# A change to a kernel

A Trainium2 kernel in raw Bass. Each change is traced through the code before it is run; then its result is given, and at the end why.

## The inputs

From the reference program:

~~~python
D_MODEL = 1024
BATCH = 1
SEQ = 1024
DEPTH = 1
ATT_HEADS = 16
ATT_KV_HEADS = 4
ATT_HEAD_DIM = D_MODEL // ATT_HEADS
ATT_WIDTH = ATT_HEADS * ATT_HEAD_DIM
ATT_KV_WIDTH = ATT_KV_HEADS * ATT_HEAD_DIM
WINDOW = 128
BLOCK = WINDOW
ROPE_THETA = 10000.0
M_HEADS = 4
M_HEAD_DIM = D_MODEL // M_HEADS
M_WIDTH = M_HEADS * M_HEAD_DIM
M_CHUNK = 64
CONV_WIDTH = 4
EPS = 1e-6
POS_OFFSET_MAX = 1024
IN_SPLITS = (ATT_WIDTH, ATT_KV_WIDTH, ATT_KV_WIDTH, ATT_WIDTH,
             M_WIDTH, M_WIDTH, M_WIDTH, M_WIDTH, M_WIDTH,
             M_HEADS, M_HEADS,
             D_MODEL, D_MODEL)
IN_WIDTH = sum(IN_SPLITS)
kernel_name = 'hybrid_swa_sink_mlstm_gated_adaln'
_drawn_inputs = setup_inputs
def setup_inputs(seed: int = 0) -> dict:
    key = jax.random.key(seed)
    ks = jax.random.split(key, 20)
    D = D_MODEL
    nrm = lambda k, shape, fan_in: jax.random.normal(k, shape, jnp.float32) * (fan_in ** -0.5)
    x = jax.random.normal(ks[0], (BATCH, SEQ, D), jnp.float32)
    c = jax.random.normal(ks[1], (BATCH, D), jnp.float32)
    offset = jax.random.randint(ks[2], (BATCH, 1), 0, POS_OFFSET_MAX, dtype=jnp.int32)
    positions = (offset + jnp.arange(SEQ, dtype=jnp.int32)[None, :]).astype(jnp.int32)
    w_ada = nrm(ks[3], (DEPTH, D, 3 * D), D)
    b_ada = 0.01 * jax.random.normal(ks[4], (DEPTH, 3 * D), jnp.float32)
    norm_w = 1.0 + 0.02 * jax.random.normal(ks[5], (DEPTH, D), jnp.float32)
    w_in = nrm(ks[6], (DEPTH, D, IN_WIDTH), D)
    b_i = 0.1 * jax.random.normal(ks[7], (DEPTH, M_HEADS), jnp.float32)
    b_f = jnp.linspace(3.0, 6.0, M_HEADS, dtype=jnp.float32)[None, :] + 0.1 * jax.random.normal(ks[8], (DEPTH, M_HEADS), jnp.float32)
    b_if = jnp.concatenate([b_i, b_f], axis=-1)
    att_sinks = 0.5 * jax.random.normal(ks[9], (DEPTH, ATT_HEADS), jnp.float32)
    conv_q = nrm(ks[10], (DEPTH, CONV_WIDTH, M_WIDTH), CONV_WIDTH)
    conv_k = nrm(ks[11], (DEPTH, CONV_WIDTH, M_WIDTH), CONV_WIDTH)
    m_norm_w = 1.0 + 0.02 * jax.random.normal(ks[12], (DEPTH, M_WIDTH), jnp.float32)
    w_att_branch = nrm(ks[13], (DEPTH, ATT_WIDTH, D), ATT_WIDTH)
    w_m_branch = nrm(ks[14], (DEPTH, M_WIDTH, D), M_WIDTH)
    w_out = nrm(ks[15], (DEPTH, D, D), D)
    final_norm_w = 1.0 + 0.02 * jax.random.normal(ks[16], (D,), jnp.float32)
    return {'x': x, 'c': c, 'positions': positions, 'w_ada': w_ada, 'b_ada': b_ada, 'norm_w': norm_w,
            'w_in': w_in, 'b_if': b_if, 'att_sinks': att_sinks, 'conv_q': conv_q, 'conv_k': conv_k,
            'm_norm_w': m_norm_w, 'w_att_branch': w_att_branch, 'w_m_branch': w_m_branch,
            'w_out': w_out, 'final_norm_w': final_norm_w}
def setup_inputs(seed=0):
    import zlib
    import numpy as np
    out = dict(_drawn_inputs(seed))
    spreads = {}
    factors = {'b_ada': 8.0,
     'norm_w': 7.333,
     'att_sinks': 200.0,
     'conv_q': 2.944,
     'conv_k': 2.836,
     'm_norm_w': 130.304,
     'final_norm_w': 24.875}
    for name, (base, spread) in spreads.items():
        noise = np.random.default_rng([zlib.crc32(name.encode()), seed]).standard_normal(out[name].shape)
        drawn = base * np.exp(spread * noise) if base else spread * noise
        out[name] = __import__('jax').numpy.asarray(drawn.astype(out[name].dtype))
    for name, factor in factors.items():
        out[name] = (out[name] * factor).astype(out[name].dtype)
    return out
~~~

## The kernel

This version passes the check below. Parts that the changes do not touch are left out, as marked.

~~~python
from contextlib import ExitStack
import numpy as np
import concourse.bass as bass
from concourse import mybir
F32 = mybir.dt.float32
F32R = mybir.dt.float32r
BF16 = mybir.dt.bfloat16
I32 = mybir.dt.int32
ALU = mybir.AluOpType
ACT = mybir.ActivationFunctionType
AX = mybir.AxisListType
P = 128
D = 1024
S = 1024
KT = D // P
NB = S // P
HALF = 512
HD = 64
# ... lines 19 to 27 left out
(AQ, AK, AV, AZ, MQ, MK, MVC, MO, MZ, MI, MF, GA, GM) = np.cumsum(
    [0, 1024, 256, 256, 1024, 1024, 1024, 1024, 1024, 1024, 4, 4, 1024]).tolist()
V_C, V_NW, V_SH, V_SC, V_CQ, V_CK, V_MN, V_N = 0, 8, 16, 24, 32, 64, 96, 104
TWO_PI = 6.283185307179586
PI_A = 6.25
PI_B = 0.033203125
PI_C = TWO_PI - PI_A - PI_B
PI_C1 = float(np.float32(round(PI_C * 2 ** 24) / 2 ** 24))
PI_C2 = PI_C - PI_C1
# ... lines 37 to 43 stand in the diff
def before(table, phase, slot=None):
    total = 0
    for name, n in table.items():
        if name == phase:
            return total
        total += n if slot is None else n[slot]
# ... lines 50 to 53 left out
    C_UNITS.append(("mv", _u))
C_UNITS += [("mo", 0), ("mo", 1), ("mo", 2), ("mo", 3)]
C_LOADS = [(MQ, 0, 0), (MQ + P, 1, 0), (MK, 2, 0), (MK + P, 3, 0), (MZ, 4, 0),
# ... lines 57 to 63 stand in the diff
def build(nc, x, c, positions, w_ada, b_ada, norm_w, w_in, b_if, att_sinks, conv_q, conv_k,
          m_norm_w, w_att, w_m, w_out, final_norm_w, inv_freq, out, row_pack, merged_dram):
    with ExitStack() as ctx:
# ... lines 67 to 69 left out
        def sem(name):
            return ctx.enter_context(nc.semaphore(name))
        def counter(name, start=1):
            s = sem(name)
            counters.append((s, start))
            return s
        def after(eng, s, n):
            eng.wait_ge(s, n + 1)
        ident = sb("ident", [P, P])
        ones = sb("ones", [P, P])
        causal = sb("causal", [P, P])
        vec_rows = sb("vec_rows", [V_N, P])
        vecs = sb("vecs", [P, V_N])
        silu_c = sb("silu_c", [P, KT])
        pos_i = sb("pos_i", [NB, P], I32)
        pos_f = sb("pos_f", [NB, P])
        pos_col = sb("pos_col", [P, NB])
        freq = sb("freq", [P, HD // 2])
# ... lines 88 to 124 left out
        def place(name, shape, dt, offset):
            at[name] = offset
            return nc.alloc_sbuf_tensor_at(name, shape, dt, offset=base + offset)
        K32 = KT * S * 4
        HT, RAW = 0, 2 * K32
        WHI, WLO = RAW + 5 * 4096, RAW + 10 * 4096
        YO = WLO + 5 * 4096
        SCR = YO + K32
        X = SCR + K32
        h_hi = place("h_hi", [P, KT, S], F32R, HT)
        h_lo = place("h_lo", [P, KT, S], F32R, HT + K32)
        raw = place("raw", [P, 5, KT, P], F32, RAW)
        w_hi = place("w_hi", [P, 5, KT, P], F32R, WHI)
        w_lo = place("w_lo", [P, 5, KT, P], F32R, WLO)
# ... lines 139 to 142 left out
        x_in = place("x_in", [P, NB, D], F32, YO)
        xnt = place("xnt", [P, KT, S], F32, SCR)
        cos = place("cos", [P, NB, HD // 2], F32, X)
        sin = place("sin", [P, NB, HD // 2], F32, X + 1024)
        later = place("later", [P, P], BF16, X + 2048)
        turned_old = place("turned_old", [P, P], BF16, X + 2304)
# ... lines 149 to 154 stand in the diff
        row_if, row_e, row_logf, row_b, row_m, row_c = (
            place(name, [P, S], F32, YO + 8192 + 4096 * n)
            for n, name in enumerate(("row_if", "row_e", "row_logf", "row_b", "row_m", "row_c")))
        row_all = place("row_all", [P, S], F32, X + 3072)
        row_keep = row_e
        roped = place("roped", [P, 2, 6, 2, 32], F32, X + 7168)
        ident_r = place("ident_r", [P, P], F32R, X + 10240)
        rot_c = place("rot_c", [P, 10, 32], F32, X + 11264)
        rot_s = place("rot_s", [P, 10, 32], F32, X + 12544)
        q_parts = place("q_parts", [P, 2, 4, 2, HD], F32R, SCR)
# ... lines 165 to 202 left out
        pp = ctx.enter_context(nc.psum_tensor("pp", [P, 8, HALF], F32))
        def bank(b):
            return pp[:, b, :]
        vec_loaded, pos_loaded, small_loaded, gate_row_loaded, dec_loaded = (
            sem("vec_loaded"), sem("pos_loaded"), sem("small_loaded"), sem("gate_row_loaded"), sem("dec_loaded"))
        x_loaded = [sem(f"x_loaded{n}") for n in range(4)]
        mod_loaded = [sem(f"mod_loaded{n}") for n in range(2 * PAIRS)]
        slot_loaded = [sem(f"slot_loaded{s}") for s in range(5)]
        w_gate_loaded = [sem(f"w_gate_loaded{n}") for n in range(2)]
        mix_loaded = [sem(f"mix_loaded{n}") for n in range(2)]
        res_loaded = x_loaded + [sem(f"res_loaded{n}") for n in range(4, NB)]
        fin_loaded = sem("fin_loaded")
        row_stored, out_stored = sem("row_stored"), sem("out_stored")
        mix_stored = [counter(f"mix_stored{n}", 16) for n in range(2)]
        slot_hi = [counter(f"slot_hi{s}") for s in range(5)]
        slot_split = [counter(f"slot_split{s}") for s in range(5)]
        slot_free = [counter(f"slot_free{s}") for s in range(5)]
        bank_full = [counter(f"bank_full{b}") for b in range(2)]
        bank_free = [counter(f"bank_free{b}") for b in range(2)]
        consts_zeroed, consts_ready, gate_slot_zeroed = sem("consts_zeroed"), sem("consts_ready"), sem("gate_slot_zeroed")
        pos_converted, vecs_turned, pos_turned, vecs_ready = sem("pos_converted"), sem("vecs_turned"), sem("pos_turned"), sem("vecs_ready")
        angle_step, sin_ready, half_sin, rope_ready = sem("angle_step"), sem("sin_ready"), sem("half_sin"), sem("rope_ready")
# ... lines 225 to 231 stand in the diff
        x_mod_ready, h_hi_ready, h_lo_ready = sem("x_mod_ready"), sem("h_hi_ready"), sem("h_lo_ready")
        gates_full, gates_out, ident_r_ready = sem("gates_full"), sem("gates_out"), sem("ident_r_ready")
        row_step, row_act, rows_turned, cols_step = sem("row_step"), sem("row_act"), sem("rows_turned"), sem("cols_step")
# ... lines 235 to 243 left out
        y_hi_ready, y_hi_late, y_lo_ready, mix_ready = sem("y_hi_ready"), sem("y_hi_late"), sem("y_lo_ready"), counter("mix_ready")
# ... lines 245 to 256 left out
        y2_hi_ready, y2_lo_ready = sem("y2_hi_ready"), sem("y2_lo_ready")
        merged_ready, g_hi_ready, g_lo_ready = (
            counter("merged_ready"), counter("g_hi_ready"), counter("g_lo_ready"))
        gate_bias_added, gate_spread, gate_ready = sem("gate_bias_added"), sem("gate_spread"), sem("gate_ready")
        res_added, res_squared, o_step, o_rms_done, out_ready = (
            sem("res_added"), sem("res_squared"), sem("o_step"), sem("o_rms_done"), sem("out_ready"))
        def unit(phase, per, i, e):
            return e % 2, before(BANK_USES, phase) + per * i + e // 2
        def use(phase, s, n):
            return before(SLOT_USES, phase, s) + n
# ... lines 267 to 275 left out
        w_in_v = w_in.rearrange("(k p) c -> p k c", p=P)
# ... lines 277 to 280 left out
        x_v = x.rearrange("(n p) d -> p n d", p=P)
        out_v = out.rearrange("(n p) d -> p n d", p=P)
        merged_v = merged_dram.rearrange("(k p) t -> p k t", p=P)
# ... lines 284 to 312 stand in the diff
            def load(src, s, uses):
                after(sp, slot_split[s], uses)
                sp.dma_start(raw[:, s, :, :], src).then_inc(slot_loaded[s], 16)
            for s in range(3, 5):
                load(w_in_v[:, :, AZ + (s - 3) * P:AZ + (s - 2) * P], s, use("A", s, 0))
            with sp.Fori(1, KVH, 1) as i:
                for s in range(2):
                    src = w_in_v[:, :, bass.ds(sp.snap(AQ + s * P + i * 256), P)]
                    load(src, s, use("A", s, 0) + i)
                src_k = w_in_v[:, :, bass.ds(sp.snap(AK + i * HD), HD)]
                src_v = w_in_v[:, :, bass.ds(sp.snap(AV + i * HD), HD)]
                after(sp, slot_split[2], use("A", 2, 0) + i)
                sp.dma_start(raw[:, 2, :, 0:HD], src_k).then_inc(slot_loaded[2], 16)
                sp.dma_start(raw[:, 2, :, HD:P], src_v).then_inc(slot_loaded[2], 16)
# ... lines 327 to 329 left out
            with sp.Fori(0, 4, 1) as i:
                for k in range(2):
# ... lines 332 to 334 left out
                    sp.dma_start(raw[:, 2 * k, :, :], src).then_inc(slot_loaded[2 * k], 16)
                    sp.dma_start(raw[:, 2 * k + 1, :, :], src_w).then_inc(slot_loaded[2 * k + 1], 16)
# ... lines 337 to 358 left out
            sp.dma_start(fin_w[:, :], final_norm_w[None, :].broadcast_to([P, D])).then_inc(fin_loaded, 16)
# ... lines 360 to 371 left out
        def _(pool):
            pool.memset(ident[:, :], 0.0).then_inc(consts_zeroed, 1)
            pool.memset(ones[:, :], 1.0).then_inc(consts_zeroed, 1)
            pool.wait_ge(consts_zeroed, 2)
            pool.affine_select(out=ident[:, :], in_=ident[:, :], compare_op=ALU.not_equal, fill=1.0, base=0,
# ... lines 377 to 383 stand in the diff
            for n in range(NB):
                pool.wait_ge(x_ms_ready, n + 1)
                pool.tensor_tensor(x_rstd[:, n:n + 1], x_ssq[:, n:n + 1], neg_half[:, n:n + 1], ALU.pow).then_inc(x_rstd_ready, 1)
# ... lines 387 to 395 left out
            def split(s, uses, loads, hi=None, lo=None):
                if hi is None:
                    after(pool, slot_free[s], uses)
                hi = w_hi[:, s, :, :] if hi is None else hi
                lo = w_lo[:, s, :, :] if lo is None else lo
                pool.wait_ge(slot_loaded[s], 16 * loads)
                parts = [slice(q * KT // 4, (q + 1) * KT // 4) for q in range(4)]
                for q in parts:
                    ins = pool.tensor_tensor(hi[:, q, :], raw[:, s, q, :], one[:, q, :], ALU.mult)
                ins.then_inc(slot_hi[s], 1)
                after(pool, slot_hi[s], uses + 1)
                for q in parts:
                    ins = pool.tensor_tensor(lo[:, q, :], raw[:, s, q, :], hi[:, q, :].bitcast(F32), ALU.subtract)
# ... lines 409 to 422 stand in the diff
            with pool.Fori(1, KVH, 1) as i:
                for s in range(5):
                    per = 2 if s == 2 else 1
                    split(s, use("A", s, 0) + i, loads("A", s, per) + per * i)
            for s in range(4):
                split(s, use("B", s, 0), loads("B", s, 1))
            after(pool, att_gated, 2 * KVH)
            for k in range(KT):
                pool.tensor_tensor(y_hi[:, k, HALF:S], y[:, k, HALF:S], ones[:, 0:1].broadcast_to([P, HALF]), ALU.mult).then_inc(y_hi_late, 1)
# ... lines 432 to 434 left out
            with pool.Fori(0, MH, 1) as i:
                for n, (_, s, k) in enumerate(C_LOADS):
                    split(s, use("C", s, k) + 2 * i, loads("C", s, k + 1) + 2 * i)
                    if n == C_MASK_AFTER - 1:
                        pool.wait_ge(dec_loaded, 16 * (i + 1))
                        d = dec[:, 0:S].rearrange("p (n t) -> p n t", n=NB)
                        pool.tensor_tensor(d, d, causal[:, None, :].broadcast_to([P, NB, P]), ALU.add).then_inc(mask_added, 1)
# ... lines 442 to 452 left out
        def _(pe):
            def passes(o, lhs, rhs, k, first, last):
                (lh, ll), (rh, rl) = lhs, rhs
                pe.matmul(o, lh, rh, start=first, stop=False)
                pe.matmul(o, lh, rl, start=False, stop=False)
                return pe.matmul(o, ll, rh, start=False, stop=last)
            def feature_unit(phase, per, i, e, s, half, src_hi, src_lo, ready=None):
# ... lines 460 to 467 left out
                ins.then_inc(bank_full[b], 1)
            def token_unit(phase, per, i, e, blk, wh, wl, n_slots):
                b, n = unit(phase, per, i, e)
                after(pe, bank_free[b], n)
                t = slice(blk * P, (blk + 1) * P)
                o = bank(b)[:, 0:n_slots * P].rearrange("p (s c) -> p s c", s=n_slots)
                for k in range(KT):
                    ins = passes(o, (h_hi[:, k, t], h_lo[:, k, t]), (wh[:, :, k, :], wl[:, :, k, :]), k, k == 0, k == KT - 1)
                ins.then_inc(bank_full[b], 1)
# ... lines 477 to 504 stand in the diff
            def turn_mod(f):
                pe.wait_ge(shift_row_out, f + 1)
                pe.wait_ge(scale_row_out, f + 1)
# ... lines 508 to 511 left out
                    pe.wait_ge(mod_row_zeroed, 1)
                for j in range(2):
                    ins = pe.transpose(bank(2)[:, j * P:(j + 1) * P], mod_row[:, j * P:(j + 1) * P], ident[:, :])
                ins.then_inc(mod_turned, 1)
# ... lines 516 to 522 stand in the diff
                        ins = pe.matmul(pp[0:GATE_COLS, 6 + half, :], w[:, 4, k, 0:GATE_COLS],
                                        h[:, k, half * HALF:(half + 1) * HALF], start=first and k == 0, stop=last and k == KT - 1,
# ... lines 525 to 538 stand in the diff
            for q in range(8, 12):
                turn_x(q)
            turn_mod(0)
            for q in range(12, 16):
                turn_x(q)
# ... lines 544 to 558 stand in the diff
                pe.transpose(bank(6)[:, 0:P], roped[:, m % 2, 4:6, :, :], ident[:, :])
            def turn_q(i, m):
                after(pe, q_lo_ready, NB * i + m + 1)
# ... lines 562 to 584 left out
            def weigh_v(i, m):
# ... lines 586 to 588 left out
                for odd in range(2):
                    for old in range(1 if m == 0 else 0, 2):
                        ins = pe.matmul(pp[odd * HD:(odd + 1) * HD, 7, 0:2 * P], v_tok[:, m - 1 + old, :],
                                        prob_t[:, old, odd * 2 * P:(odd + 1) * 2 * P],
                                        start=(old == (1 if m == 0 else 0)), stop=(old == 1), skip_group_check=True)
# ... lines 594 to 601 stand in the diff
                                after(pe, slot_split[s], use("A", s, 1) + i)
                        token_unit("A", 6, i, u, u, w_hi[:, 0:3], w_lo[:, 0:3], 3)
                    else:
                        s = 3 + (u - NB) // 2
                        if u % 2 == 0:
                            after(pe, slot_split[s], use("A", s, 1) + i)
                        feature_unit("A", 6, i, u, s, u % 2, h_hi, h_lo)
                    if u == 0 and before_head is not None:
                        weigh_v(before_head, NB - 1)
# ... lines 611 to 710 left out
            for half in range(2):
# ... lines 712 to 717 left out
                for n in range(NB):
# ... lines 719 to 723 left out
                    t = slice(n * P, (n + 1) * P)
                    for k in range(KT):
                        ins = passes(o, (g_hi[:, k, t], g_lo[:, k, t]), (wh[:, :, k, :], wl[:, :, k, :]), k, k == 0, k == KT - 1)
                    ins.then_inc(bank_full[b], 1)
        @block.scalar
        def _(act):
            def full(phase, per, i, e):
# ... lines 731 to 736 stand in the diff
            for n in range(NB):
                act.wait_ge(x_loaded[n // 2], 16)
                if n:
                    act.wait_ge(x_squared, n)
                act.activation(junk, x_in[:, n, :], ACT.Square, scale=D ** -0.5, accum_out=x_ssq[:, n:n + 1]).then_inc(x_squared, 1)
            def shift_row(f):
                act.wait_ge(mod_rows_full, f + 1)
                act.wait_ge(mod_row_zeroed, 1)
# ... lines 745 to 751 stand in the diff
                act.activation(xnt[:, q % 8, q // 8 * HALF:(q // 8 + 1) * HALF], bank(4 + q % 4), ACT.Copy).then_inc(x_evac, 1)
            for f in range(PAIRS):
                if f:
                    shift_row(f)
# ... lines 756 to 765 stand in the diff
                if n == 0:
                    act.wait_ge(gates_full, 1)
                    act.wait_ge(small_loaded, 16 * 3)
                    for half in range(2):
                        t = slice(half * HALF, (half + 1) * HALF)
# ... lines 771 to 786 left out
            def q_high(i, m):
# ... lines 788 to 790 left out
                act.activation(q_parts[:, m % 2, :, 0, :], roped[:, m % 2, 0:4, :, :].rearrange("p h a d -> p h (a d)"), ACT.Copy).then_inc(q_hi_ready, 1)
            def copy_qk(i, m):
                after(act, qk_turned, NB * i + m + 1)
                after(act, scores_full, NB * i + m)
                act.activation(q_t[:, :, :], bank(2).rearrange("p (g t) -> p g t", g=4), ACT.Copy).then_inc(qk_copied, 1)
                act.activation(k_hi[:, m * P:(m + 1) * P], bank(6)[:, 0:P], ACT.Copy).then_inc(qk_copied, 1)
# ... lines 797 to 803 left out
            def copy_att(i, m):
                after(act, att_full, NB * i + m + 1)
                dst = y[:, bass.ds(2 * i, 2), m * P:(m + 1) * P]
                act.activation(dst, bank(7)[:, 0:2 * P].rearrange("p (a t) -> p a t", a=2), ACT.Copy).then_inc(att_copied, 1)
            def attend(i, first):
                for u in range(14):
# ... lines 810 to 819 left out
                    if 9 <= u <= 12:
# ... lines 821 to 826 left out
                        act.activation(silu_az[:, (e - NB) // 2, half * HALF:(half + 1) * HALF], bank(b), ACT.Silu).then_inc(bank_free[b], 1)
# ... lines 828 to 833 left out
            for k in range(KT):
                act.activation(y_hi[:, k, 0:HALF], y[:, k, 0:HALF], ACT.Copy).then_inc(y_hi_ready, 1)
# ... lines 836 to 853 left out
            with act.Fori(0, MH, 1) as i:
                after(act, head_set, i + 1)
                for e, (kind, n) in enumerate(C_UNITS):
# ... lines 857 to 862 left out
                    if kind in ("mq", "mk"):
# ... lines 864 to 867 left out
                        act.activation(xpad[:, CW - 1 + (n % 2) * HALF:CW - 1 + (n % 2 + 1) * HALF], bank(b), ACT.Copy).then_inc(bank_free[b], 1)
                        if n % 2 and (kind, n) != ("mk", 3):
                            conv_out(i, kind, n)
                    if kind == "mv":
# ... lines 872 to 874 left out
                        act.activation(v_aug[:, n % 2, 0:MD], bank(b)[:, 0:MD], ACT.Copy).then_inc(v_ready, 1)
                        after(act, v_ready, NB * i + n + 1)
                        after(act, k_turned, NB * i + n + 1)
                        act.activation(k_w[:, n % 2, :], bank(2)[:, 0:MD], ACT.Copy, scale=h_cols[:, n, 2:3]).then_inc(k_weighted, 1)
# ... lines 879 to 892 left out
                    if (kind == "mv" and n >= 1) or (kind, n) == ("mo", 0):
                        if m:
# ... lines 895 to 897 left out
                            act.activation(inter[:, :], bank(4)[:, 0:MV], ACT.Copy, scale=h_cols[:, m, 1:2]).then_inc(inter_ready, 1)
# ... lines 899 to 905 left out
            act.dma_start(gate_row[0:1, :], b_ada[None, 2 * D:3 * D]).then_inc(gate_row_loaded, 16)
# ... lines 907 to 919 left out
            for half in range(2):
                t = slice(half * HALF, (half + 1) * HALF)
                for k in range(KT):
                    act.activation(y2_hi[:, k, t], y[:, k, t], ACT.Copy).then_inc(y2_hi_ready, 1)
# ... lines 924 to 927 left out
            with act.Fori(0, 2, 1) as i:
                load_mix(i, 0)
                for s in range(4):
                    for half in range(2):
# ... lines 932 to 936 left out
                        act.activation(dst, merged[:, None, :], ACT.Copy).then_inc(g_hi_ready, 1)
# ... lines 938 to 949 left out
        def _(dve):
            def full(phase, per, i, e):
                b, n = unit(phase, per, i, e)
                after(dve, bank_full[b], n + 1)
# ... lines 954 to 961 stand in the diff
            def norm_x(n):
                dve.wait_ge(x_rstd_ready, n + 1)
                dve.tensor_scalar(x_in[:, n, :], x_in[:, n, :], x_rstd[:, n:n + 1], None, ALU.mult).then_inc(x_normed, 1)
            shape = [P, NB, HD // 2]
# ... lines 966 to 972 stand in the diff
                elif k == 1:
                    dve.wait_ge(angle_step, 1)
                    dve.tensor_scalar(turns[:, :, :], ang[:, :, :], 1.0 / TWO_PI, None, ALU.mult).then_inc(angle_step, 1)
                elif k == 2:
                    dve.wait_ge(angle_step, 2)
                    dve.tensor_copy(turns_i[:, :, :], turns[:, :, :]).then_inc(angle_step, 1)
                elif k == 3:
                    dve.wait_ge(angle_step, 3)
                    dve.tensor_copy(turns[:, :, :], turns_i[:, :, :]).then_inc(angle_step, 1)
                elif k < 8:
                    dve.wait_ge(angle_step, k)
                    dve.scalar_tensor_tensor(out=ang[:, :, :], in0=turns[:, :, :], scalar=-(PI_A, PI_B, PI_C1, PI_C2)[k - 4],
                                             in1=ang[:, :, :], op0=ALU.mult, op1=ALU.add).then_inc(angle_step, 1)
                elif k == 8:
                    dve.wait_ge(angle_step, 8)
                    dve.tensor_scalar(ang[:, :, :], ang[:, :, :], PI_TOP, -PI_TOP, ALU.min, ALU.max).then_inc(angle_step, 1)
            mean_square(0)
            for n in range(NB):
# ... lines 991 to 998 stand in the diff
                dve.wait_ge(mod_row_zeroed, 1)
# ... lines 1000 to 1005 stand in the diff
                dve.tensor_tensor(shift[:, t], turned[:, :, 0], vecs[:, V_SH + 2 * f:V_SH + 2 * f + 2], ALU.add).then_inc(mod_step, 1)
                dve.wait_ge(mod_step, 3 * f + 2)
                dve.scalar_tensor_tensor(out=scale1[:, t], in0=scale_t[:, t], scalar=1.0, in1=vecs[:, V_NW + 2 * f:V_NW + 2 * f + 2],
# ... lines 1009 to 1025 stand in the diff
            dve.wait_ge(sin_ready, 1)
            dve.wait_ge(rope_ready, 2)
            dve.wait_ge(consts_ready, 5)
            def gate_row_step(n):
# ... lines 1030 to 1042 left out
                if n == 9:
                    dve.wait_ge(row_act, 2)
                    dve.scalar_tensor_tensor(out=row_logf[0:4, :], in0=row_if[32:36, :], scalar=0.0, in1=row_e[32:36, :],
                                             op0=ALU.min, op1=ALU.subtract).then_inc(row_step, 1)
                    dve.wait_ge(row_step, 6)
                    dve.tensor_tensor_scan(out=row_b[0:4, :], data0=row_keep[0:4, :], data1=row_logf[0:4, :], initial=0.0,
                                           op0=ALU.mult, op1=ALU.add).then_inc(row_step, 1)
                if n == 10:
                    dve.tensor_tensor_scan(out=row_m[0:4, :], data0=row_logf[0:4, :], data1=row_if[0:4, :], initial=0.0,
                                           op0=ALU.add, op1=ALU.max).then_inc(row_step, 1)
                if n == 11:
                    dve.wait_ge(row_step, 7)
                    dve.tensor_tensor(row_all[0:4, :], row_if[0:4, :], row_b[0:4, :], ALU.subtract).then_inc(row_step, 1)
                    dve.wait_ge(row_step, 8)
                    dve.tensor_tensor(row_c[0:4, :], row_b[0:4, :], row_m[0:4, :], ALU.subtract).then_inc(row_step, 1)
                    dve.tensor_copy(m_prev[:, 1:NB], row_m[0:4, P - 1:S - P:P]).then_inc(row_step, 1)
                if n == 12:
# ... lines 1060 to 1062 left out
                    dve.tensor_tensor(row_all[32:36, :].rearrange("h (n t) -> h n t", n=NB), c3,
                                      m_prev[:, :, None].broadcast_to([4, NB, P]), ALU.add).then_inc(row_step, 1)
                    dve.tensor_tensor(row_all[64:68, :].rearrange("h (n t) -> h n t", n=NB), a3,
                                      c3[:, :, P - 1:P].broadcast_to([4, NB, P]), ALU.add).then_inc(row_step, 1)
            def softmax_max(i, m):
# ... lines 1068 to 1071 left out
                dve.copy_predicated(window(1), later[:, None, :].bitcast(mybir.dt.int16).broadcast_to([P, 4, P]), old).then_inc(window_merged, 1)
                after(dve, window_merged, NB * i + m + 1)
                dve.tensor_reduce(s_max[:, :], window(1), AX.X, ALU.max).then_inc(max_done, 1)
# ... lines 1075 to 1080 left out
                dve.tensor_tensor(sink_d[:, :], neg_m[:, :], h_neg_sink[:, :, :].rearrange("p b a -> p (b a)"),
                                  ALU.subtract).then_inc(neg_m_done, 1)
            def rope(i, m):
# ... lines 1084 to 1089 left out
                dve.tensor_copy(v_tok[:, m, :], bank(b)[:, 5 * HD:6 * HD]).then_inc(v_copied, 1)
                dve.tensor_tensor(rot_c[:, :, :], qk, cos[:, m:m + 1, :].broadcast_to(tab), ALU.mult).then_inc(rope_product, 1)
                dve.tensor_tensor(rot_s[:, :, :], qk, sin[:, m:m + 1, :].broadcast_to(tab), ALU.mult).then_inc(rope_product, 1)
# ... lines 1093 to 1098 left out
                dve.tensor_tensor(r[:, 0:5, 0, :], pc[:, :, 0, :], ps[:, :, 1, :], ALU.subtract).then_inc(bank_free[b], 1)
                dve.tensor_tensor(r[:, 0:5, 1, :], pc[:, :, 1, :], ps[:, :, 0, :], ALU.add).then_inc(rope_done, 1)
# ... lines 1101 to 1103 left out
            def q_low(i, m):
                after(dve, q_hi_ready, NB * i + m + 1)
                dve.tensor_tensor(q_parts[:, m % 2, :, 1, :], roped[:, m % 2, 0:4, :, :].rearrange("p h a d -> p h (a d)"),
                                  q_parts[:, m % 2, :, 0, :].bitcast(F32), ALU.subtract).then_inc(q_lo_ready, 1)
            def k_low(i, m):
                after(dve, qk_copied, 2 * (NB * i + m + 1))
                dve.tensor_tensor(k_lo[:, m * P:(m + 1) * P], bank(6)[:, 0:P], k_hi[:, m * P:(m + 1) * P].bitcast(F32),
                                  ALU.subtract).then_inc(k_lo_ready, 1)
            def normalise(i, m):
                after(dve, exp_done, 5 * (NB * i + m + 1))
                dve.tensor_tensor(p_den[:, :], p_sum[:, :], sink_e[:, :], ALU.add).then_inc(den_step, 1)
# ... lines 1115 to 1119 left out
            def split_window(i, m):
                after(dve, probs_turned, NB * i + m + 1)
                after(dve, att_full, NB * i + m)
                for part, keep in ((0, turned_old), (1, turned_new)):
                    if m or part:
                        dve.tensor_tensor(prob_t[:, part, :].rearrange("p (g t) -> p g t", g=4),
                                          bank(5).rearrange("p (g t) -> p g t", g=4),
                                          keep[:, None, :].broadcast_to([P, 4, P]), ALU.mult).then_inc(prob_t_ready, 1)
# ... lines 1128 to 1162 left out
            for half in range(2):
                t = slice(half * HALF, (half + 1) * HALF)
                for k in range(KT):
                    dve.wait_ge(y_hi_late if half else y_hi_ready, k + 1)
                    dve.tensor_tensor(y_lo[:, k, t], y[:, k, t], y_hi[:, k, t].bitcast(F32), ALU.subtract).then_inc(y_lo_ready, 1)
# ... lines 1168 to 1201 left out
            def numerator(i, n):
# ... lines 1203 to 1205 left out
                else:
                    after(dve, inter_ready, 7 * i + n)
                    dve.tensor_tensor(num[:, n, :], inter[:, :], bank(5)[:, 0:MV], ALU.add).then_inc(num_ready, 1)
                if n < NB - 1:
                    after(dve, kv_full, 7 * i + n + 1)
                    for f in range(2):
                        if n == 0:
                            dve.tensor_copy(state[:, f, :], bank(6 + f)[:, 0:MV]).then_inc(state_ready, 1)
                        else:
                            after(dve, state_ready, 14 * i + 2 * n + f)
                            dve.scalar_tensor_tensor(out=state[:, f, :], in0=state[:, f, :], scalar=dec[:, S + n:S + n + 1],
                                                     in1=bank(6 + f)[:, 0:MV], op0=ALU.mult, op1=ALU.add).then_inc(state_ready, 1)
# ... lines 1218 to 1224 left out
            with dve.Fori(0, MH, 1) as i:
# ... lines 1226 to 1236 left out
                for e, (kind, n) in enumerate(C_UNITS):
                    b, uses = unit("C", 12, i, e)
                    if kind in ("mq", "mk") and n % 2:
# ... lines 1240 to 1244 left out
                        for j in range(CW):
                            if j == 0:
                                dve.tensor_scalar(conv[:, :], xpad[:, 0:S], taps[:, 0, n // 2:n // 2 + 1], None, ALU.mult).then_inc(conv_step, 1)
                            else:
                                after(dve, conv_step, 4 * (4 * i + f) + j)
                                dve.scalar_tensor_tensor(out=conv[:, :], in0=xpad[:, j:j + S], scalar=taps[:, j, n // 2:n // 2 + 1],
                                                         in1=conv[:, :], op0=ALU.mult, op1=ALU.add).then_inc(conv_step, 1)
# ... lines 1252 to 1255 left out
                    if (kind, n) == ("mo", 0):
                        numerator(i, NB - 1)
                        after(dve, h_squared, NB * (i + 1))
                        dve.tensor_scalar(h_ms[:, :], h_ssq[:, :], 1.0 / MD, EPS, ALU.mult, ALU.add).then_inc(h_norm_step, 1)
# ... lines 1260 to 1271 left out
                for q in range(4):
# ... lines 1273 to 1276 left out
                    dve.tensor_tensor(dst, bank(2 + q)[:, None, :], gate_m[:, f:f + 1, half * HALF:(half + 1) * HALF], ALU.mult).then_inc(ym_ready, 1)
# ... lines 1278 to 1280 left out
            with dve.Fori(0, 2, 1) as i:
                for s in range(4):
                    dve.wait_ge(w_gate_loaded[s % 2], 16 * (2 * i + s // 2 + 1))
                    after(dve, gate_sum, 4 * i + s)
                    dve.scalar_tensor_tensor(out=gate_acc[:, :], in0=w_gate[:, s % 2, :], scalar=silu_c[:, bass.ds(4 * i + s, 1)],
                                             in1=gate_acc[:, :], op0=ALU.mult, op1=ALU.add).then_inc(gate_sum, 1)
# ... lines 1287 to 1372 left out
~~~

## The check

Each version is built for the chip and then run in the instruction-level simulator with its race detector on. The run must end, and the outputs must be finite and agree with the reference within bounds. A version can fail by a data race, a semaphore race, a deadlock, NaN or inf, wrong values, a read of memory that it has not written, or a refusal by the build. The simulator fills memory that was never written with NaN and refuses most reads of bytes that still belong to an earlier tile.

## Change 1, to the kernel above

~~~diff
--- before.py
+++ after.py
@@ -37,7 +37,7 @@
 PI_TOP = 3.1415925
 SLOT_USES = {"G": (0, 0, 0, 0, 1), "A": (4,) * 5, "B": (4, 4, 4, 4, 0), "C": (8,) * 5,
              "D1": (2, 2, 2, 0, 2), "D2": (2, 2, 2, 0, 2), "E": (1, 1, 1, 1, 0), "E2": (1, 1, 1, 1, 0)}
-SLOT_DMAS = {"G": (0, 0, 0, 0, 2), "A": (4, 4, 8, 4, 4), "B": (4, 4, 4, 4, 0), "C": (8,) * 5,
+SLOT_DMAS = {"G": (0, 0, 0, 0, 1), "A": (4, 4, 8, 4, 4), "B": (4, 4, 4, 4, 0), "C": (8,) * 5,
              "D1": (2, 2, 2, 0, 2), "D2": (2, 2, 2, 0, 2), "E": (1, 1, 1, 1, 0), "E2": (1, 1, 1, 1, 0)}
 D_SLOTS = (0, 1, 2, 4)
 BANK_USES = {"A": 24, "B": 16, "C": 48, "D1": 8, "D2": 8, "E": 8}
@@ -57,7 +57,6 @@
            (MVC, 0, 1), (MVC + P, 1, 1), (MZ + P, 2, 1), (MO, 3, 1), (MO + P, 4, 1)]
 PAIRS = KT // 2
 GATE_COLS = 64
-EARLY_UNITS = 2
 C_SLOT = {"mq0": (0, 0), "mq1": (1, 0), "mk0": (2, 0), "mk1": (3, 0), "mz0": (4, 0), "mz1": (2, 1),
           "mo0": (3, 1), "mo1": (4, 1)}
 C_MASK_AFTER = 2
@@ -149,6 +148,7 @@
         turned_new = place("turned_new", [P, P], BF16, X + 2560)
         neg_col = place("neg_col", [P, 1], F32, X + 2816)
         mod_row = place("mod_row", [P, 2 * P], F32, X + 3072)
+        gate_raw = place("gate_raw", [P, KT, 8], F32, X + 4096)
         ang = place("ang", [P, NB, HD // 2], F32, X + 11264)
         turns = place("turns", [P, NB, HD // 2], F32, X + 12288)
         turns_i = place("turns_i", [P, NB, HD // 2], I32, X + 13312)
@@ -225,7 +225,7 @@
         pos_copied, sink_negated = sem("pos_copied"), sem("sink_negated")
         x_squared, x_ms_ready, x_rstd_ready, x_normed = (
             sem("x_squared"), sem("x_ms_ready"), sem("x_rstd_ready"), sem("x_normed"))
-        x_turned, x_evac = sem("x_turned"), sem("x_evac")
+        x_turned, x_evac, x_evac_dve = sem("x_turned"), sem("x_evac"), sem("x_evac_dve")
         silu_c_ready, mod_row_zeroed, mod_rows_full, mod_turned, mod_step = (
             sem("silu_c_ready"), sem("mod_row_zeroed"), sem("mod_rows_full"), sem("mod_turned"), sem("mod_step"))
         shift_row_out, scale_row_out = sem("shift_row_out"), sem("scale_row_out")
@@ -284,29 +284,22 @@
         block = ctx.enter_context(nc.Block())
         @block.sync
         def _(sp):
-            for rows, v, n in ((V_C, c, 8), (V_NW, norm_w, 8), (V_SH, b_ada[0:D], 8), (V_SC, b_ada[D:2 * D], 8),
-                               (V_CQ, conv_q, 32), (V_CK, conv_k, 32), (V_MN, m_norm_w, 8)):
-                sp.dma_start(vec_rows[rows:rows + n, :], v.rearrange("(r p) -> r p", p=P)).then_inc(vec_loaded, 16)
-            sp.dma_start(pos_i[:, :], positions.rearrange("(n p) -> n p", p=P)).then_inc(pos_loaded, 16)
             for n in range(4):
                 sp.dma_start(x_in[:, 2 * n:2 * n + 2, :], x_v[:, 2 * n:2 * n + 2, :]).then_inc(x_loaded[n], 16)
-            sp.dma_start(freq[:, :], inv_freq[None, :].broadcast_to([P, HD // 2])).then_inc(pos_loaded, 16)
             def load_mod(f):
                 for a in range(2):
                     src = w_ada_v[:, :, a * D + f * 2 * P:a * D + (f + 1) * 2 * P]
                     sp.dma_start(w_mod[f][:, a, :, :], src).then_inc(mod_loaded[2 * f + a], 16)
             load_mod(0)
-            sp.wait_ge(gate_slot_zeroed, 1)
-            sp.dma_start(raw[:, 4, :, 0:4], w_in_v[:, :, MI:MI + 4]).then_inc(slot_loaded[4], 16)
-            sp.dma_start(raw[:, 4, :, 32:36], w_in_v[:, :, MF:MF + 4]).then_inc(slot_loaded[4], 16)
+            sp.dma_start(gate_raw[:, :, :], w_in_v[:, :, MI:MI + 8]).then_inc(slot_loaded[4], 16)
+            load_mod(1)
             sp.dma_start(raw[:, 0, :, :], w_in_v[:, :, AQ:AQ + P]).then_inc(slot_loaded[0], 16)
-            load_mod(1)
+            load_mod(2)
+            sp.wait_ge(x_turned, 16)
+            load_mod(3)
             sp.dma_start(raw[:, 1, :, :], w_in_v[:, :, AQ + P:AQ + 2 * P]).then_inc(slot_loaded[1], 16)
-            load_mod(2)
             sp.dma_start(raw[:, 2, :, 0:HD], w_in_v[:, :, AK:AK + HD]).then_inc(slot_loaded[2], 16)
             sp.dma_start(raw[:, 2, :, HD:P], w_in_v[:, :, AV:AV + HD]).then_inc(slot_loaded[2], 16)
-            sp.wait_ge(x_turned, 16)
-            load_mod(3)
             for q in range(2):
                 sp.dma_start(bias_if[32 * q:32 * q + 4, :], b_if[4 * q:4 * q + 4, None]).then_inc(small_loaded, 16)
             sp.dma_start(sink[:, :], att_sinks[None, :].broadcast_to([P, 16])).then_inc(small_loaded, 16)
@@ -377,7 +370,8 @@
                                pattern=[[-1, P]], channel_multiplier=1).then_inc(consts_ready, 1)
             pool.memset(neg_half[:, :], -0.5).then_inc(consts_zeroed, 1)
             pool.memset(mod_row[:, :], 0.0).then_inc(mod_row_zeroed, 1)
-            pool.memset(raw[:, 4, :, 0:GATE_COLS], 0.0).then_inc(gate_slot_zeroed, 1)
+            for w in (w_hi, w_lo):
+                pool.memset(w[:, 4, :, 0:GATE_COLS].bitcast(F32), 0.0).then_inc(gate_slot_zeroed, 1)
             for s, start in counters:
                 pool.nop().then_inc(s, start)
             pool.wait_ge(consts_zeroed, 3)
@@ -409,14 +403,20 @@
                 ins.then_inc(slot_split[s], 1)
             def loads(phase, s, n):
                 return before(SLOT_DMAS, phase, s) + n
-            gate_one = ones[:, 0:1, None].broadcast_to([P, KT, GATE_COLS])
-            gate_raw, gate_hi, gate_lo = (t[:, 4, :, 0:GATE_COLS] for t in (raw, w_hi, w_lo))
-            pool.wait_ge(slot_loaded[4], 16 * loads("G", 4, 2))
-            pool.tensor_tensor(gate_hi, gate_raw, gate_one, ALU.mult).then_inc(slot_hi[4], 1)
+            pool.wait_ge(gate_slot_zeroed, 2)
+            pool.wait_ge(slot_loaded[4], 16 * loads("G", 4, 1))
+            gate_one = ones[:, 0:1, None].broadcast_to([P, KT, 4])
+            gate_cols = ((0, 0), (4, 32))
+            for c0, c1 in gate_cols:
+                ins = pool.tensor_tensor(w_hi[:, 4, :, c1:c1 + 4], gate_raw[:, :, c0:c0 + 4], gate_one, ALU.mult)
+            ins.then_inc(slot_hi[4], 1)
             after(pool, slot_hi[4], use("G", 4, 1))
-            pool.tensor_tensor(gate_lo, gate_raw, gate_hi.bitcast(F32), ALU.subtract).then_inc(slot_split[4], 1)
-            for s in range(3):
-                split(s, use("A", s, 0), loads("A", s, 2 if s == 2 else 1))
+            for c0, c1 in gate_cols:
+                ins = pool.tensor_tensor(w_lo[:, 4, :, c1:c1 + 4], gate_raw[:, :, c0:c0 + 4], w_hi[:, 4, :, c1:c1 + 4].bitcast(F32),
+                                         ALU.subtract)
+            ins.then_inc(slot_split[4], 1)
+            for s in range(2):
+                split(s, use("A", s, 0), loads("A", s, 1))
             pool.wait_ge(h_lo_ready, KT)
             for s in range(3, 5):
                 split(s, use("A", s, 0), loads("A", s, 1))
@@ -477,28 +477,26 @@
             pe.wait_ge(consts_ready, 1)
             pe.wait_ge(vec_loaded, 16 * 7)
             pe.transpose(bank(2)[:, 0:V_N], vec_rows[:, :], ident[0:V_N, 0:V_N]).then_inc(vecs_turned, 1)
-            pe.wait_ge(pos_converted, 1)
-            pe.transpose(bank(3)[:, 0:NB], pos_f[:, :], ident[0:NB, 0:NB]).then_inc(pos_turned, 1)
             def turn_x(q):
                 half, k = q // 8, q % 8
                 b = 4 + q % 4
                 if k == 0:
                     pe.wait_ge(x_normed, 4 * half + 4)
                 if q >= 4:
-                    pe.wait_ge(x_evac, q - 3)
+                    pe.wait_ge((x_evac, x_evac_dve)[q % 2], (q - 4) // 2 + 1)
                 for n in range(4):
                     ins = pe.transpose(bank(b)[:, n * P:(n + 1) * P], x_in[:, 4 * half + n, k * P:(k + 1) * P], ident[:, :])
                 ins.then_inc(x_turned, 1)
             def mod_rows(f):
                 if f == 0:
                     pe.wait_ge(silu_c_ready, 1)
-                    pe.wait_ge(pos_copied, 1)
                 else:
                     pe.wait_ge(shift_row_out, f)
                     pe.wait_ge(scale_row_out, f)
                 for a in range(2):
                     pe.wait_ge(mod_loaded[2 * f + a], 16)
-                    for k in range(KT):
+                for k in range(KT):
+                    for a in range(2):
                         ins = pe.matmul(pp[64 * a:64 * a + 1, 3, 0:2 * P], silu_c[:, k:k + 1], w_mod[f][:, a, k, :],
                                         start=(k == 0), stop=(k == KT - 1), skip_group_check=True)
                 ins.then_inc(mod_rows_full, 1)
@@ -516,7 +514,8 @@
             def gates(k):
                 if k == 0:
                     after(pe, slot_split[4], use("G", 4, 1))
-                    pe.wait_ge(x_evac, 16)
+                    pe.wait_ge(x_evac, 8)
+                    pe.wait_ge(x_evac_dve, 8)
                 pe.wait_ge(h_lo_ready, k + 1)
                 for w, h, first, last in ((w_hi, h_hi, True, False), (w_hi, h_lo, False, False), (w_lo, h_hi, False, True)):
                     for half in range(2):
@@ -525,14 +524,6 @@
                                         skip_group_check=True)
                 if k == KT - 1:
                     ins.then_inc(gates_full, 1)
-            def early_units(ks):
-                for k in ks:
-                    for u in range(EARLY_UNITS):
-                        t = slice(u * P, (u + 1) * P)
-                        o = bank(u)[:, 0:3 * P].rearrange("p (s c) -> p s c", s=3)
-                        ins = passes(o, (h_hi[:, k, t], h_lo[:, k, t]), (w_hi[:, 0:3, k, :], w_lo[:, 0:3, k, :]), k, k == 0, k == KT - 1)
-                        if k == KT - 1:
-                            ins.then_inc(bank_full[u], 1)
             for q in range(8):
                 turn_x(q)
             mod_rows(0)
@@ -544,15 +535,13 @@
             for f in range(1, PAIRS):
                 mod_rows(f)
                 turn_mod(f)
+                if f == 1:
+                    pe.wait_ge(pos_converted, 1)
+                    pe.transpose(bank(2)[:, 2 * P:2 * P + NB], pos_f[:, :], ident[0:NB, 0:NB]).then_inc(pos_turned, 1)
                 for k in range(2 * f - 2, 2 * f):
                     gates(k)
-            pe.wait_ge(x_squared, NB)
-            for s in range(3):
-                after(pe, slot_split[s], use("A", s, 1))
-            early_units(range(0, KT - 2))
             for k in range(KT - 2, KT):
                 gates(k)
-            early_units(range(KT - 2, KT))
             def turn_k(i, m):
                 after(pe, rope_done, 2 * (NB * i + m + 1))
                 after(pe, k_lo_ready, NB * i + m)
@@ -594,8 +583,6 @@
                 ins.then_inc(att_full, 1)
             def attend(i, before_head=None):
                 for u in range(12):
-                    if before_head is None and u < EARLY_UNITS:
-                        continue
                     if u < NB:
                         if u == 0:
                             for s in range(3):
@@ -731,6 +718,11 @@
                 b, n = unit(phase, per, i, e)
                 after(act, bank_full[b], n + 1)
                 return b
+            for rows, v, n in ((V_C, c, 8), (V_NW, norm_w, 8), (V_SH, b_ada[0:D], 8), (V_SC, b_ada[D:2 * D], 8),
+                               (V_CQ, conv_q, 32), (V_CK, conv_k, 32), (V_MN, m_norm_w, 8)):
+                act.dma_start(vec_rows[rows:rows + n, :], v.rearrange("(r p) -> r p", p=P)).then_inc(vec_loaded, 16)
+            act.dma_start(pos_i[:, :], positions.rearrange("(n p) -> n p", p=P)).then_inc(pos_loaded, 16)
+            act.dma_start(freq[:, :], inv_freq[None, :].broadcast_to([P, HD // 2])).then_inc(pos_loaded, 16)
             act.wait_ge(vecs_ready, 1)
             act.activation(silu_c[:, :], vecs[:, V_C:V_C + KT], ACT.Silu).then_inc(silu_c_ready, 1)
             junk = pp[:, 0:2, :].rearrange("p b c -> p (b c)")
@@ -745,7 +737,7 @@
                 if f:
                     act.wait_ge(mod_turned, f)
                 act.activation(mod_row[0:1, :], pp[0:1, 3, 0:2 * P], ACT.Copy).then_inc(shift_row_out, 1)
-            for q in range(16):
+            for q in range(0, 16, 2):
                 if q == 8:
                     shift_row(0)
                 act.wait_ge(x_turned, q + 1)
@@ -756,10 +748,12 @@
                 for k in range(2 * f, 2 * f + 2):
                     act.wait_ge(x_mod_ready, k + 1)
                     act.activation(h_hi[:, k, :], xnt[:, k, :], ACT.Copy).then_inc(h_hi_ready, 1)
-                if f == 1:
+                if f == 2:
                     act.wait_ge(angle_step, 9)
                     act.activation(sin[:, :, :], ang[:, :, :], ACT.Sin).then_inc(sin_ready, 1)
                     act.activation(turns[:, :, :], ang[:, :, :], ACT.Sin, scale=0.5).then_inc(half_sin, 1)
+            act.wait_ge(slot_loaded[2], 16 * (before(SLOT_DMAS, "A", 2) + 2))
+            act.activation(w_hi[:, 2, :, :], raw[:, 2, :, :], ACT.Copy).then_inc(slot_hi[2], 1)
             act.wait_ge(h_lo_ready, KT)
             act.activation(ident_r[:, :], ident[:, :], ACT.Copy).then_inc(ident_r_ready, 1)
             def gate_row_step(n):
@@ -954,8 +948,6 @@
                 return b
             dve.wait_ge(vecs_turned, 1)
             dve.tensor_copy(vecs[:, :], bank(2)[:, 0:V_N]).then_inc(vecs_ready, 1)
-            dve.wait_ge(pos_loaded, 16 * 2)
-            dve.tensor_copy(pos_f[:, :], pos_i[:, :]).then_inc(pos_converted, 1)
             def mean_square(n):
                 dve.wait_ge(x_squared, n + 1)
                 dve.tensor_scalar(x_ssq[:, n:n + 1], x_ssq[:, n:n + 1], EPS, None, ALU.add).then_inc(x_ms_ready, 1)
@@ -966,7 +958,7 @@
             def angle_step_of(k):
                 if k == 0:
                     dve.wait_ge(pos_turned, 1)
-                    dve.tensor_copy(pos_col[:, :], bank(3)[:, 0:NB]).then_inc(pos_copied, 1)
+                    dve.tensor_copy(pos_col[:, :], bank(2)[:, 2 * P:2 * P + NB]).then_inc(pos_copied, 1)
                     dve.wait_ge(pos_copied, 1)
                     dve.tensor_tensor(ang[:, :, :], pos_col[:, :, None].broadcast_to(shape), freq[:, None, :].broadcast_to(shape),
                                       ALU.mult).then_inc(angle_step, 1)
@@ -991,8 +983,11 @@
                 if n + 1 < NB:
                     mean_square(n + 1)
                 norm_x(n)
-                angle_step_of(n)
-            angle_step_of(NB)
+            def evac_x(q):
+                dve.wait_ge(x_turned, q + 1)
+                dve.tensor_copy(xnt[:, q % 8, q // 8 * HALF:(q // 8 + 1) * HALF], bank(4 + q % 4)).then_inc(x_evac_dve, 1)
+            for q in range(1, 8, 2):
+                evac_x(q)
             for f in range(PAIRS):
                 t = slice(2 * f, 2 * f + 2)
                 dve.wait_ge(mod_rows_full, f + 1)
@@ -1000,6 +995,9 @@
                 if f:
                     dve.wait_ge(mod_turned, f)
                 dve.tensor_copy(mod_row[64:65, :], pp[64:65, 3, 0:2 * P]).then_inc(scale_row_out, 1)
+                if f == 0:
+                    for q in range(9, 16, 2):
+                        evac_x(q)
                 dve.wait_ge(mod_turned, f + 1)
                 turned = bank(2)[:, 0:2 * P].rearrange("p (j c) -> p j c", j=2)
                 dve.tensor_tensor(scale_t[:, t], turned[:, :, 64], vecs[:, V_SC + 2 * f:V_SC + 2 * f + 2], ALU.add).then_inc(mod_step, 1)
@@ -1009,17 +1007,27 @@
                                          op0=ALU.add, op1=ALU.mult).then_inc(mod_step, 1)
                 dve.wait_ge(mod_step, 3 * f + 3)
                 for k in range(2 * f, 2 * f + 2):
-                    dve.wait_ge(x_evac, NB + k + 1)
+                    if k % 2 == 0:
+                        dve.wait_ge(x_evac, (NB + k) // 2 + 1)
+                    else:
+                        dve.wait_ge(x_evac_dve, (NB + k) // 2 + 1)
                     dve.tensor_scalar(xnt[:, k, :], xnt[:, k, :], scale1[:, k:k + 1], shift[:, k:k + 1],
                                       ALU.mult, ALU.add).then_inc(x_mod_ready, 1)
                 for k in range(2 * f, 2 * f + 2):
                     dve.wait_ge(h_hi_ready, k + 1)
                     dve.tensor_tensor(h_lo[:, k, :], xnt[:, k, :], h_hi[:, k, :].bitcast(F32), ALU.subtract).then_inc(h_lo_ready, 1)
-                if f == 2:
-                    dve.wait_ge(half_sin, 1)
-                    dve.tensor_tensor(turns[:, :, :], turns[:, :, :], turns[:, :, :], ALU.mult).then_inc(rope_ready, 1)
-                    dve.wait_ge(rope_ready, 1)
-                    dve.tensor_scalar(cos[:, :, :], turns[:, :, :], -2.0, 1.0, ALU.mult, ALU.add).then_inc(rope_ready, 1)
+                if f == 0:
+                    dve.wait_ge(pos_loaded, 16 * 2)
+                    dve.tensor_copy(pos_f[:, :], pos_i[:, :]).then_inc(pos_converted, 1)
+                if f == 1:
+                    for n in range(NB + 1):
+                        angle_step_of(n)
+            after(dve, slot_hi[2], use("A", 2, 1))
+            dve.tensor_tensor(w_lo[:, 2, :, :], raw[:, 2, :, :], w_hi[:, 2, :, :].bitcast(F32), ALU.subtract).then_inc(slot_split[2], 1)
+            dve.wait_ge(half_sin, 1)
+            dve.tensor_tensor(turns[:, :, :], turns[:, :, :], turns[:, :, :], ALU.mult).then_inc(rope_ready, 1)
+            dve.wait_ge(rope_ready, 1)
+            dve.tensor_scalar(cos[:, :, :], turns[:, :, :], -2.0, 1.0, ALU.mult, ALU.add).then_inc(rope_ready, 1)
             dve.wait_ge(small_loaded, 16 * 3)
             dve.tensor_scalar(neg_sink[:, :], sink[:, :], -1.0, None, ALU.mult).then_inc(sink_negated, 1)
             dve.wait_ge(sink_negated, 1)
~~~

### Trace

1. Hunks in order.
 - `SLOT_DMAS["G"]` slot 4 goes 2→1. `EARLY_UNITS` goes. `gate_raw` [P,8,8] F32 is placed at X+4096. Semaphore `x_evac_dve` is new.
 - SP: vector, position and `freq` loads go to the ACT queue; one 8-column gate load; slots 1 and 2 move behind `x_turned` 16.
 - Pool: zeroes `w_hi`/`w_lo` slot 4 columns 0:64, splits gate columns from `gate_raw`, and no longer splits slot 2.
 - PE: the pos transpose moves from bank 3 to `bank(2)[:, 256:264]`, after `turn_mod(1)`; `turn_x` waits on two counters; `mod_rows` interleaves a=0 and a=1; early units go.
 - ACT: evacuates even q, takes sin at f==2, makes `w_hi` slot 2.
 - DVE: evacuates odd q, makes `w_lo` slot 2, moves the angles and `pos_f`.

2. Gate load. `np.cumsum` puts MF = MI+4, so `MI:MI+8` holds both groups. One DMA gives `slot_loaded[4]` = 16, and Pool waits 16·1. The next slot 4 load waits `slot_split[4]` ≥ 2, after Pool's wait. The A loads then count from before = 1, matching.

3. `gate_raw` takes X+4096..4352, beside `mod_row` (X+3072..4096) and inside `row_all` (X+3072..7168). `row_all` is first written in row step 1, after `gates_full`, which follows `slot_split[4]`. Closed as far as printed placements go; `w_mod` placement is left out.

4. Zero columns. PE reads `w[:, 4, k, 0:GATE_COLS]`. Pool zeroes both tensors, waits `gate_slot_zeroed` 2, then writes 0:4 and 32:36. Columns 4:32 and 36:64 stay zero. The memset view is a 4-byte bitcast; the Trainium skill does not forbid it.

5. Evacuation. Does `turn_x(q)` wait for q−4? q=4: x_evac ≥ 1 (q=0). q=9: DVE ≥ 3 (1,3,5). q=15: (11)//2+1 = 6, i.e. 1..11. Banks match because q and q−4 share one. DVE modulation: k=0 needs x_evac ≥ 5 (q=8), k=7 needs DVE ≥ 8 (q=15). `gates(0)` waits 8 and 8 before using banks 6 and 7. Correct.

6. Deadlock in the opening? DVE norms all eight blocks, evacuates 1,3,5,7, waits `mod_rows_full` 1. PE finishes q 0..7, runs `mod_rows(0)` on `silu_c_ready`. ACT evacuates 0,2,4,6 and does `shift_row(0)`; DVE writes the scale row, then evacuates 9..15. PE q 8..11 need q 4..7 and `x_normed` 8. `turn_mod(0)` needs both rows, already given. PE q=12 needs q=8 and q=13 needs q=9, both available. No cycle.

7. `mod_rows` interleaving: outputs are partitions 0 and 64 of bank 3. The Trainium skill's PSUM page says `first_mm` clears bits only over the written quadrants of the bank, and that groups in different quadrants are independent. Quadrants 0 and 2 do not disturb each other. The sums survive.

8. Slot 2. SP's two DMAs give 32; ACT waits 16·(0+2), increments `slot_hi[2]` to 2; DVE waits ≥ 2, increments `slot_split[2]` to 2. PE waits ≥ 2 at u=0. SP's i=1 load waits ≥ 2. Pool's i=1 split waits `slot_free[2]` ≥ 2, which the DVE gives only in `rope`, after its own `slot_split[2]` increment. Then Pool waits `slot_hi[2]` ≥ 3, its own increment. Both waits ≥ 2 need the start nop and the new increment, so no other increment meets them.

9. Removed early units also carried `pe.wait_ge(x_squared, NB)`, protecting banks 0 and 1 from ACT's `junk`. `turn_x(8)` waits `x_normed` 8, which follows every `x_squared`. The order survives. Units 0 and 1 now run in `attend`, so `bank_full` still gets two increments.

10. Angles. DVE f=0 increments `pos_converted`. PE transposes pos at f=1, DVE at the end of f=1 copies it and runs k=0..8, giving `angle_step` 9. ACT waits 9 at f==2. DVE f=2 does not need the sine, so no cycle. `rope_ready` and `half_sin` come after f=3, before rope.

11. Bank 2 at f=1. PE's `turn_mod(1)` ends with
`ins.then_inc(mod_turned, 1)`, making 2. PE then runs
`pe.wait_ge(pos_converted, 1)` and `pe.transpose(bank(2)[:, 2 * P:2 * P + NB], ...)`.
DVE, in f=1, runs `dve.wait_ge(mod_turned, f + 1)` (2) and reads `turned = bank(2)[:, 0:2 * P]` in two `tensor_tensor` additions. Is the pos write ordered with these reads?

12. `pos_converted` is incremented at the end of DVE's f=0, before `scale_row_out` reaches 2. `turn_mod(1)` waits `scale_row_out` 2, so the `pos_converted` wait is already met when PE reaches it and holds nothing back. No wait on `mod_step` 5 stands between `turn_mod(1)` and the pos transpose. On the other side DVE waits only `mod_turned` 2, given before that transpose; `pos_turned` is waited on later, in `angle_step_of(0)`. The two DVE reads and the PE write are therefore unordered.

13. Do the locations matter? Columns 0:256 and 256:264 are disjoint bytes, yet the bank is one (512 fp32). The transpose output has 128 partitions, so all four quadrants are shared with the 128-partition reads. The Trainium skill's PSUM page says a TensorE write and a VectorE read in one bank × quadrant collide at disjoint columns too, and tells kernels to guard by bank × quadrant, not address. Partition separation, which saves the two row copies of bank 3, is absent here.

14. The next pair: `turn_mod(2)` writes bank 2 while DVE reads pos columns? It waits `scale_row_out` 3, which DVE issues after its own `pos_copied` wait. Ordered. The vecs copy precedes `turn_mod(0)` through `vecs_ready` and `silu_c_ready`. Only step 12's pair is open.

15. Ranking: the one open defect is the unordered PE write of pos beside DVE's f=1 reads of `turned` in bank 2. Whether the accesses overlap depends on timing, but no wait excludes it on any schedule. The counts, slots, values and waits elsewhere close. Remaining doubt: a detector that compares only bytes would let it through. The forecast is a PSUM bank conflict.

Verdict before the run: it fails with a data race (chance of passing: 40 in 100).

### Result

The version failed with a data race.

~~~text
PsumBankConflict: PSUM bank conflict (core 0): DVE READ(pp) and the earlier PE WRITE(pp) both use PSUM bank 2, partitions 0-31, and nothing orders them: the earlier instruction is PE instruction #102 and engine DVE is only synchronized with PE instructions through #101.
Prior Instruction I-1306 :  PE Matmult wait:S[pos_converted]>=1 out=[dt.float32@pp_set+1280:[[4096, 128], [1, 8]]] in=[dt.float32@ident_set:[[128, 8], [1, 8]], dt.float32@pos_f_set:[[128, 8], [1, 128]]] start_tensor_calc=True stop_tensor_calc=True is_transpose=True tile_size=(32, 128) tile_position=(0, 0)  update:S[pos_turned]++1
Current Instruction I-6152 : DVE TensorTensor wait:S[mod_turned]>=2 out=[dt.float32@scale_t_set+2:[[8, 128], [1, 2]]] in=[dt.float32@pp_set+1088:[[4096, 128], [128, 2]], dt.float32@vecs_set+26:[[104, 128], [1, 2]]] op=AluOpType.add  update:S[mod_step]++1
~~~

## Trying a fix

Steps 11 to 13 found this fault: I-1306 is the pos transpose into bank 2, and I-6152 is the `scale_t` read after `mod_turned` 2. DVE is synchronized through PE #101, one short. PE must wait for both reads, `mod_step` 5, before transposing.

~~~diff
--- before.py
+++ after.py
@@ -538,4 +538,5 @@
                 if f == 1:
                     pe.wait_ge(pos_converted, 1)
+                    pe.wait_ge(mod_step, 5)
                     pe.transpose(bank(2)[:, 2 * P:2 * P + NB], pos_f[:, :], ident[0:NB, 0:NB]).then_inc(pos_turned, 1)
                 for k in range(2 * f - 2, 2 * f):
~~~

Pair 0 gives `mod_step` 3; the `scale_t` and `shift` additions of pair 1 give 4 and 5, so the transpose follows both reads. The sixth increment itself waits for 5, so the count is safe. DVE reaches 5 on `mod_turned` 2, already given, so no cycle arises. The remaining risk is a later fault hidden by this one, chiefly in the left-out placements that `gate_raw` may overlap. Chance of passing: 83 in 100.

The patched version passed the check.

The pass confirms that `mod_step` 5 orders the pos transpose after both f=1 reads without a deadlock; the patched version was not run on a chip. The patch cures the fault. It gives up the transpose's overlap with those reads. Moving the `pos_converted` wait and the transpose ahead of `turn_mod(f)` at f=1 would serve too (not run): `pos_converted` follows the f=0 reads, and `mod_turned` 2 would follow the transpose.

## Why change 1 failed

The deciding rule is the one that step 13 takes from the PSUM page: guard by bank × quadrant, not by address. Before the change the pos transpose went to bank 3, ahead of `turn_mod`, and `mod_rows(0)` waited `pos_copied` 1 before reusing that bank. A run on a chip could go wrong: that page measured such overlaps raising `PSUM_COLLISION` with wrong reads, if the two meet in time (not run here).

The trace in hindsight. The forecast was right, by the true cause. Steps 11 to 13 decided it, and they hold. Recounted: `turn_x(15)` waits `x_evac_dve` 6, DVE's k=7 waits 8, and `mod_step` 5 is 3·1+2. The result settles step 15's doubt about a detector that compares only bytes, since the reported read takes columns 64 and 192 and the reported write columns 256 to 263. Step 3's statement that `row_all` is first written in row step 1 and step 8's account of `slot_free[2]` rest partly on left-out lines; the patched version's pass showed no fault there.

To carry over. When a read or a write of PSUM is moved to another bank or another time, check every other engine's access to that bank and quadrant, reads included, and find the waits that order each with it; disjoint columns do not separate them.
